# A change to a kernel

A Trainium2 kernel in Tile. Each change is traced through the code before it is run; then its result is given, and at the end why.

## The inputs

From the reference program:

~~~python
D_MODEL = 1024
BATCH = 1
SEQ = 128
DEPTH = 2
DEC_BATCH = 1
DEC_SEQ = 256
PAST_LEN = 128
GRID_W = 64
N_EVEN = (DEPTH + 1) // 2
N_ODD = DEPTH // 2
MLA_HEADS = 8
Q_LORA = 384
KV_LORA = 256
QK_NOPE = 64
QK_ROPE = 32
V_HEAD = 64
CONV_CH = 512
CONV_W = 31
CONV_PAD = CONV_W // 2
GQA_HEADS = 16
GQA_KV_HEADS = 4
GQA_HEAD_DIM = 64
D_FF = 2816
MACARON = 0.5
N_MOD = 9
Q_BLOCK = 128
ROPE_BASE = 10000.0
EPS = 1e-6
IN_A = Q_LORA + KV_LORA + QK_ROPE + 2 * CONV_CH
MIX_A = MLA_HEADS * V_HEAD + CONV_CH
IN_C = (GQA_HEADS + 2 * GQA_KV_HEADS) * GQA_HEAD_DIM
MIX_C = GQA_HEADS * GQA_HEAD_DIM
kernel_name = 'hybrid_mla_conformer_gqa_diffusion_step'
~~~

The reference program's inputs, by name, type and shape:

~~~text
x_prompt: float32 [1, 128, 1024]
x_sample: float32 [1, 256, 1024]
cache_mla_ckv: float32 [1, 1, 128, 256]
cache_mla_krope: float32 [1, 1, 128, 32]
cache_gqa_k: float32 [1, 1, 128, 4, 64]
cache_gqa_v: float32 [1, 1, 128, 4, 64]
c: float32 [1, 1024]
c_ctx: float32 [1024]
g_ff1: float32 [2, 1024]
w_ff1_in: float32 [2, 1024, 5632]
w_ff1_out: float32 [2, 2816, 1024]
g_mix: float32 [2, 1024]
g_ff2: float32 [2, 1024]
w_ff2_in: float32 [2, 1024, 5632]
w_ff2_out: float32 [2, 2816, 1024]
w_mod: float32 [2, 1024, 9216]
b_mod: float32 [2, 9216]
w_in_a: float32 [1, 1024, 1696]
g_q_lora: float32 [1, 384]
w_q_up: float32 [1, 384, 768]
g_kv_lora: float32 [1, 256]
w_kv_up: float32 [1, 256, 1024]
w_dw: float32 [1, 31, 512]
b_dw: float32 [1, 512]
g_conv_ln: float32 [1, 512]
b_conv_ln: float32 [1, 512]
w_out_a: float32 [1, 1024, 1024]
w_in_c: float32 [1, 1024, 1536]
g_q_head: float32 [1, 64]
g_k_head: float32 [1, 64]
w_out_c: float32 [1, 1024, 1024]
g_final: float32 [1024]
~~~

## The kernel

This version passes the check below. Parts that the changes do not touch are left out, as marked.

~~~python
from collections import deque
import concourse.bass as bass
import concourse.tile as tile
from concourse import mybir
F32 = mybir.dt.float32
F32R = mybir.dt.float32r
BF16 = mybir.dt.bfloat16
I32 = mybir.dt.int32
AF = mybir.ActivationFunctionType
ALU = mybir.AluOpType
AX = mybir.AxisListType
PSUM = bass.MemoryType.PSUM
P = 128
D = 1024
ND = D // P
DFF = 2816
NF = DFF // P
NH = NF // 2
T = 384
TL = 256
TC = T - TL
TB = T + 2
UN = 2048
EPS = 1e-6
NRAW = 3
NRAWM = 2
BG1 = 4
BG2 = 8
PN = 2
NPC = 1
EV = 0
PB = (4, 2, 2)
ORD = (0, 1, 2, 3, 4, 5, 6)
FPOS = (4, 3, 2, 1)
NP_A = 0
NP_FFN = 512
NP_MIX = 1024
SEG = ((0, TL, 0), (TL, T, 1))
# ... lines 39 to 46 stand in the diff
class Step:
# ... lines 48 to 58 stand in the diff
    def run(self):
        nc, tc, a = self.nc, self.tc, self.a
        with tc.tile_pool(name="const", bufs=1) as const, \
                tc.tile_pool(name="raw", bufs=NRAW) as rawp, \
                tc.tile_pool(name="split", bufs=2) as splitp, \
                tc.tile_pool(name="tmp", bufs=2) as tmp, \
                tc.tile_pool(name="pmm", bufs=PB[0], space=PSUM) as pmm, \
                tc.tile_pool(name="ptr", bufs=PB[1], space=PSUM) as ptr, \
                tc.tile_pool(name="pax", bufs=PB[2], space=PSUM) as pax:
            self.const, self.rawp, self.splitp, self.tmp = const, rawp, splitp, tmp
            self.pmm, self.ptr, self.pax = pmm, ptr, pax
            self.body()
    def ps_mm(self):
        return self.pmm.tile([P, 512], F32, tag="mm", name="ps_mm")
    def ps_tr(self):
        return self.ptr.tile([P, 512], F32, tag="tr", name="ps_tr")
    def ps_ax(self):
        return self.pax.tile([P, 512], F32, tag="ax", name="ps_ax")
    def tb(self, tag, cols=T, bufs=None, dt=F32):
        return self.tmp.tile([P, cols], dt, tag=tag, name=tag, bufs=bufs)
    def setup(self):
        nc, a, const = self.nc, self.a, self.const
        c = lambda shape, name, dt=F32: const.tile(shape, dt, tag=name, name=name)
        self.vec = c([P, NV], "vec")
        self.cst = c([P, NK], "cst")
        self.X = c([P, ND, T], "X")
        self.Hh = c([P, ND, TB], "Hh", F32R)
        self.Hl = c([P, ND, TB], "Hl", F32R)
        self.R = c([P, T], "R")
        self.ssq = c([P, T], "ssq")
        self.epad = c([P, ND, 32], "epad")
        nc.scalar.dma_start(out=self.vec, in_=a["vec"])
        nc.scalar.dma_start(out=self.cst, in_=a["cst"])
        nc.vector.memset(self.epad, 0.0)
        self.hsel = self.cst[:, K_HSEL:K_HSEL + 2]
        self.one = self.cst[:, K_COL:K_COL + 1]
        self.ident = self.cst[:, K_ID:K_ID + P]
        self.ones = self.cst[:, K_ONE:K_ONE + P]
        nc.scalar.activation(self.epad[:, :, 0:2],
                             self.vec[:, V_C:V_C + 2 * ND].rearrange("p (k c) -> p k c", c=2), AF.Silu)
    def load_e(self):
        self.eb = self.ffnp.tile([P, 2, D], F32, tag="eb", name="eb")
        self.nc.scalar.dma_start(out=self.eb, in_=self.a["cc"].unsqueeze(0).to_broadcast([P, 2, D]))
        self.nc.scalar.activation(self.eb, self.eb, AF.Silu)
# ... lines 103 to 109 stand in the diff
            units = rings[r]
            while loaded[r] < min(n, len(units)):
                s = units[loaded[r]]
                pool = self.rawp if r == "raw" else self.ffnp
# ... lines 114 to 122 stand in the diff
            s.lo = self.splitp.tile([P, UN], F32R, tag="lo", name="wlo")
            n = s.cols
            self.nc.scalar.copy(s.hi[:, :n], s.raw[:, :n])
            m = n - self.npool * n // UN
            for eng, c0, c1 in ((self.nc.gpsimd, m, n), (self.nc.vector, 0, m)):
                if c1 > c0:
                    eng.tensor_tensor(out=s.lo[:, c0:c1], in0=s.raw[:, c0:c1],
                                      in1=s.hi[:, c0:c1].bitcast(F32), op=ALU.subtract)
            done_split.add(id(s))
        consumed = set()
        def retire():
# ... lines 134 to 140 stand in the diff
            for x in steps[i:]:
                if x.ap is not None and x.split:
                    if id(x) not in done_split:
                        if x.raw is None:
                            break
                        split(x)
                        consumed.add(id(x))
                        retire()
                    want += 1
                    if want == 2:
                        break
            if prev is not None and prev.post:
                prev.post()
            if s.mm:
                s.mm(s)
            while self.mid:
# ... lines 157 to 163 stand in the diff
            prev = s
        if prev is not None and prev.post:
            prev.post()
        while self.later:
            due, self.later = self.later, []
            for f in due:
                f()
    def pop_mid(self):
        if self.mid:
            self.mid.pop(0)()
    def pop_bg(self, n):
        for _ in range(n):
# ... lines 176 to 180 left out
            self.bg.insert(1, q) if len(self.bg) else self.bg.append(q)
    def mm3(self, out, hi, lo, rh, rl, start, stop):
        mm = self.nc.tensor.matmul
        mm(out, lhsT=lo, rhs=rh, start=start, stop=False)
        mm(out, lhsT=hi, rhs=rl, start=False, stop=False)
        mm(out, lhsT=hi, rhs=rh, start=False, stop=stop)
    def mod_steps(self, l, v):
        nc = self.nc
        st = {}
        def mm_u(u):
            def mm(s):
                if u == 0:
                    st["ps"] = self.ps_ax()
                ps = st["ps"]
                for kk in range(2):
                    for j in range(4):
                        nc.tensor.matmul(ps[32 * j:32 * j + 32, 0:256],
                                         lhsT=self.epad[:, 2 * u + kk, :],
                                         rhs=s.raw[:, kk * D + 256 * j:kk * D + 256 * j + 256],
                                         start=(u == 0 and kk == 0), stop=(u == 3 and kk == 1),
                                         tile_position=(0, 32 * j))
            return mm
        def post():
            sb = self.tb("g")[:, 0:256]
            nc.scalar.copy(sb, st["ps"][:, 0:256])
            def fin():
                ps = self.ps_ax()
                for h in range(2):
                    nc.tensor.matmul(ps[:, 8 * h:8 * h + 8], lhsT=sb[:, P * h:P * h + P],
                                     rhs=self.cst[:, K_MSEL:K_MSEL + 8], start=True, stop=True)
                m = self.const.tile([P, ND, 2], F32, tag=f"mod{l}_{v}", name=f"mod{l}_{v}")
                o = V_BMOD + (l * 9 + v) * ND
                b = self.vec[:, o:o + ND].rearrange("p (j h) -> p h j", h=2).unsqueeze(3)
                nc.vector.tensor_tensor(out=m.rearrange("p (j h) c -> p h j c", h=2),
                                        in0=ps[:, 0:16].rearrange("p (h j c) -> p h j c", h=2, c=2),
# ... lines 216 to 227 stand in the diff
                for d in range(2):
                    for c in range(2):
                        out = raw[:, d]
                        if c == 0:
                            out = self.ffnp.tile([P, D], BF16, tag="junk", name="junk")
                        nc.vector.scalar_tensor_tensor(out=out, in0=raw[:, d], scalar=1.0, in1=self.eb[:, c],
                                                       op0=ALU.mult, op1=ALU.mult,
                                                       accum_out=st["m"][:, 2 * u + d, c:c + 1])
            return go
        def post():
            m = st["m"]
            o = V_BMOD + (l * 9 + v) * ND
            nc.vector.tensor_tensor(out=m, in0=m, in1=self.vec[:, o:o + ND].unsqueeze(2).to_broadcast([P, ND, 2]),
                                    op=ALU.add)
            self.mod_finish(l, v, m)
        return [Step(self.a["wmt"][l, v, u], UN, False, unit(u), post if u == 3 else None, "rawm") for u in range(4)]
    def mod_finish(self, l, v, m):
        nc = self.nc
        if v in (SC1, SCM, SC2):
            g = {SC1: V_GF1, SCM: V_GMIX, SC2: V_GF2}[v] + l * ND
            nc.vector.scalar_tensor_tensor(
                out=m, in0=m, scalar=1.0,
                in1=self.vec[:, g:g + ND].unsqueeze(2).to_broadcast([P, ND, 2]),
                op0=ALU.add, op1=ALU.mult)
# ... lines 252 to 270 stand in the diff
        if d == 0:
            nc.scalar.activation(self.ssq, self.X[:, d, :], AF.Square)
        else:
            sq = self.tb("sq", 399)[:, :T]
            nc.scalar.activation(sq, self.X[:, d, :], AF.Square)
            nc.gpsimd.tensor_tensor(out=self.ssq, in0=self.ssq, in1=sq, op=ALU.add)
    def sum_r(self):
        ps = self.ps_ax()
        for t in range(3):
            self.nc.tensor.matmul(ps[:, t:t + 1], lhsT=self.ssq[:, t * P:t * P + P], rhs=self.one, start=True, stop=True)
        r = self.tb("r3", 3)
        self.rsqrt(r, ps[:, 0:3], 3, 1.0 / D)
        self.spread(self.R, r)
    def spread(self, out, r):
        ps = self.ps_ax()
        g = r.shape[1] // 3
        n = P // g
        for t in range(3):
            for i in range(g):
                kw = {"tile_position": (0, n * i)} if g > 1 else {}
                self.nc.tensor.matmul(ps[n * i:n * i + n, t * P:t * P + P],
                                      lhsT=r[:, g * t + i:g * t + i + 1].to_broadcast([P, n]), rhs=self.ident,
                                      start=True, stop=True, **kw)
        self.nc.scalar.copy(out, ps[:, :T])
    def rsqrt(self, out, src, n, scale):
        ve = self.nc.vector
        v, w = self.tb("rsv", 16)[:, :n], self.tb("rsw", 16)[:, :n]
        ve.tensor_scalar(out=v, in0=src, scalar1=scale, scalar2=EPS, op0=ALU.mult, op1=ALU.add)
        ve.tensor_scalar(out=out.bitcast(I32), in0=v.bitcast(I32), scalar1=-0.5, scalar2=float(0x5F3759DF),
                         op0=ALU.mult, op1=ALU.add)
        for _ in range(3):
            ve.tensor_tensor(out=w, in0=out, in1=out, op=ALU.mult)
            ve.scalar_tensor_tensor(out=w, in0=w, scalar=-0.5, in1=v, op0=ALU.mult, op1=ALU.mult)
            ve.scalar_tensor_tensor(out=out, in0=w, scalar=1.5, in1=out, op0=ALU.add, op1=ALU.mult)
    def resid(self, d, ps, gate, nxt):
        nc = self.nc
        for s0, s1, c in SEG:
            nc.vector.scalar_tensor_tensor(
# ... lines 309 to 315 stand in the diff
    def ffn(self, l, which, fill_in, fill_out, nxt, before=()):
        nc = self.nc
        wi, wo = self.a["wi"][l, which], self.a["wo"][l, which]
        gkey = (l, (G1, G2)[which])
# ... lines 320 to 341 stand in the diff
                    nc.vector.tensor_copy(ba, pa[:, T:TB])
                    ta = self.tb("ta")
                    nc.vector.tensor_tensor(out=ta, in0=pa[:, :T], in1=self.R, op=ALU.mult)
                    sa = self.tb("sa")
                    for s0, s1, c in SEG:
                        nc.scalar.activation(sa[:, s0:s1], ta[:, s0:s1], AF.Silu, bias=ba[:, c:c + 1])
                    bb = self.tb("bb", 2)
                    nc.vector.tensor_copy(bb, pb[:, T:TB])
                    t2 = self.tb("t2")
                    nc.vector.tensor_tensor(out=t2, in0=pb[:, :T], in1=self.R, op=ALU.mult)
                    g = self.tb("g")
                    for s0, s1, c in SEG:
                        nc.vector.scalar_tensor_tensor(
                            out=g[:, s0:s1], in0=t2[:, s0:s1], scalar=bb[:, c:c + 1], in1=sa[:, s0:s1],
# ... lines 356 to 362 stand in the diff
                        st["p"] = self.ps_mm()
                    hi = s.hi[:, :NH * P].rearrange("p (k m) -> p k m", m=P)
                    lo = s.lo[:, :NH * P].rearrange("p (k m) -> p k m", m=P)
                    for k in range(NH):
                        f = h * NH + k
                        self.mm3(st["p"][:, :T], hi[:, k], lo[:, k], Gh[:, f], Gl[:, f], f == 0, f == NF - 1)
                def post():
                    self.resid(d, st["p"], self.mods[gkey], nxt)
                return Step(wo[d, h], NH * P, True, mm, post if h else None)
            fill = deque(fill_in)
# ... lines 373 to 378 stand in the diff
            steps.extend(fill)
            fill = deque(fill_out)
            n, m = len(fill), 0
            for d in range(ND):
                st = {}
                for h in range(2):
                    steps.append(out_step(d, h, st))
                    while fill and m < (2 * d + h + 1) * n / (2 * ND - 2):
                        steps.append(fill.popleft())
                        m += 1
            steps.extend(fill)
            self.stream(steps)
    def in_unit(self, ap, posts):
        st = {}
        def mm(s):
            ps = [self.ps_mm() for _ in posts]
            st["p"] = ps
            hi = s.hi.rearrange("p (a k m) -> p a k m", a=2, m=P)
            lo = s.lo.rearrange("p (a k m) -> p a k m", a=2, m=P)
            for k in range(ND):
                for i, p in enumerate(ps):
                    self.mm3(p[:, :TB], hi[:, i, k], lo[:, i, k], self.Hh[:, k], self.Hl[:, k],
                             k == 0, k == ND - 1)
                if k == 4:
                    self.pop_mid()
        def post():
            for f, p in zip(posts, st["p"]):
                f(p)
        return Step(ap, UN, True, mm, post)
    def norm_in(self, ps, out):
        nc = self.nc
        b = self.tb("ba", 2)
        nc.vector.tensor_copy(b, ps[:, T:TB])
        t = self.tb("ta")
        nc.vector.tensor_tensor(out=t, in0=ps[:, :T], in1=self.R, op=ALU.mult)
        for s0, s1, c in SEG:
# ... lines 415 to 425 left out
    def attention(self, pool, heads, MXh, MXl, pairs):
        nc = self.nc
        S = {}
# ... lines 429 to 434 left out
                    kw = {"tile_position": (rows.start, 0)} if pairs else {}
# ... lines 436 to 439 left out
        def softmax(h):
            s0, s1 = S.pop(h)
            sc, nsc = heads[h][4], heads[h][5]
# ... lines 443 to 464 left out
        def pv(hs):
            pts = []
            for h in hs:
# ... lines 468 to 470 left out
                ta, tb = self.ps_tr(), self.ps_tr()
# ... lines 472 to 500 left out
    def out_steps(self, w, MXh, MXl, gate, nxt):
        steps = []
        def step(u):
            st = {}
            def mm(s):
                hi = s.hi.rearrange("p (a k m) -> p a k m", a=2, m=P)
                lo = s.lo.rearrange("p (a k m) -> p a k m", a=2, m=P)
                st["p"] = [self.ps_mm(), self.ps_mm()]
                for k in range(ND):
                    for i, p in enumerate(st["p"]):
                        self.mm3(p[:, :T], hi[:, i, k], lo[:, i, k], MXh[:, k], MXl[:, k], k == 0, k == ND - 1)
            def post():
                for i, p in enumerate(st["p"]):
                    self.resid(2 * u + i, p, gate(), nxt)
            return Step(w[u], UN, True, mm, post)
        return [step(u) for u in range(ND // 2)]
    def mixer_a(self, l, fill, nxt):
        nc, a, tc = self.nc, self.a, self.tc
        with tc.tile_pool(name="ma", bufs=1, reuse_waits="tile") as mp:
# ... lines 520 to 526 left out
            with tc.tile_pool(name="map", bufs=1, reuse_waits="tile") as pp:
# ... lines 528 to 541 left out
                def p_cq(i):
                    def f(ps):
# ... lines 544 to 552 left out
                        if i == 2:
                            def sums():
# ... lines 555 to 560 left out
                                sc = float(96) ** -0.5
# ... lines 562 to 567 left out
                    def f(ps):
                        self.norm_in(ps, cat[:, i, P:512])
                        sq = pp.tile([P, T], F32, tag="sqk", name="sqk", bufs=2)
                        nc.scalar.activation(sq, cat[:, i, P:512], AF.Square)
                        kvs.append(sq)
                        if i == 1:
                            self.later.append(ckv_norm)
# ... lines 575 to 598 left out
                    def f(ps):
                        b = self.tb("ba", 2)
                        nc.vector.tensor_copy(b, ps[:, T:TB])
                        t = self.tb("ta")
                        nc.vector.tensor_tensor(out=t, in0=ps[:, :T], in1=self.R, op=ALU.mult)
                        ua[j] = (t, b)
# ... lines 605 to 607 left out
                    def f(ps):
                        b = self.tb("bb", 2)
                        nc.vector.tensor_copy(b, ps[:, T:TB])
                        t = self.tb("t2")
                        nc.vector.tensor_tensor(out=t, in0=ps[:, :T], in1=self.R, op=ALU.mult)
                        g = self.tb("sa")
                        for s0, s1, c in SEG:
                            nc.scalar.activation(g[:, s0:s1], t[:, s0:s1], AF.Sigmoid, bias=b[:, c:c + 1])
                        at, ab = ua[j]
                        for (s0, s1, c), o in zip(SEG, (15, 286)):
                            nc.vector.scalar_tensor_tensor(out=ub[j][:, o:o + s1 - s0], in0=at[:, s0:s1],
                                                           scalar=ab[:, c:c + 1], in1=g[:, s0:s1],
                                                           op0=ALU.add, op1=ALU.mult)
                        taps(j)
# ... lines 622 to 642 left out
                def q_step(u):
                    st = {}
                    def mm(s):
                        hi = s.hi[:, :1536].rearrange("p (h k m) -> p h k m", h=4, m=P)
                        lo = s.lo[:, :1536].rearrange("p (h k m) -> p h k m", h=4, m=P)
                        st["p"] = []
                        for h in range(4):
                            p = self.ps_mm()
                            st["p"].append(p)
                            for k in range(3):
                                self.mm3(p[:, :T], hi[:, h, k], lo[:, h, k], cqh[:, k], cql[:, k], k == 0, k == 2)
                    def post():
                        for h, p in enumerate(st["p"]):
                            nc.vector.tensor_tensor(out=qT[4 * u + h], in0=p[:, :T], in1=ropeq[:, h % 2], op=ALU.mult)
                    return Step(a["wqu"][u], 1536, True, mm, post)
                def kv_step():
                    st = {}
                    def mm(s):
                        hi = s.hi.rearrange("p (k m) -> p k m", k=2)
# ... lines 662 to 681 left out
                def bg(s):
                    post = s.post
                    def f():
                        if post:
                            post()
                        self.pop_bg(BG1)
                    s.post = f
                    return s
                steps = [self.in_unit(w[j], [p_ua(j), p_ub(j)]) for j in range(4)]
# ... lines 691 to 693 left out
                steps = [steps[i] for i in ORD]
# ... lines 695 to 702 left out
            with tc.tile_pool(name="maa", bufs=1, reuse_waits="tile") as ap:
# ... lines 704 to 750 left out
    def mixer_c(self, l, fill, nxt):
        nc, a, tc = self.nc, self.a, self.tc
        with tc.tile_pool(name="mc", bufs=1, reuse_waits="tile") as mp:
# ... lines 754 to 758 left out
            sc = [t1([P, 6], f"sc{i}") for i in range(8)]
# ... lines 760 to 771 left out
            st = {}
# ... lines 773 to 794 left out
                def f(ps):
                    vb = mp.tile([P, T], F32, tag="vb", name="vb", bufs=2)
                    self.norm_in(ps, vb)
                    nc.scalar.dma_start(out=a["o_gv"][i], in_=vb[:, TL:T])
                    def tr():
                        p = self.ps_tr()
                        for t in range(3):
                            nc.tensor.transpose(p[:, t * P:t * P + P], vb[:, t * P:t * P + P], self.ident)
                        nc.vector.tensor_copy(Vt[:, 1:4, i * P:i * P + P],
                                              p[:, 0:T].rearrange("p (a b) -> p a b", b=P))
                    self.later.append(tr)
                return f
            def p_q(i):
                def f(ps):
                    qb = mp.tile([P, T], F32, tag="qb", name="qb", bufs=2)
                    self.norm_in(ps, qb)
                    sq = mp.tile([P, T], F32, tag="sqq", name="sqq", bufs=3)
                    nc.scalar.activation(sq, qb, AF.Square)
                    self.rope(qb[:, :TL], ropeq[:, 0], ropeq[:, 1], SWAP16, qT[i][:, :TL], mp)
                    nc.scalar.activation(qT[i][:, TL:T], qb[:, TL:T], AF.Copy, scale=gq)
                    def sums():
                        ps = self.ps_ax()
                        p = ps[:, 0:6].rearrange("p (h t) -> p h t", t=3)
                        for t in range(3):
                            nc.tensor.matmul(p[:, :, t], lhsT=sq[:, t * P:t * P + P],
                                             rhs=self.hsel, start=True, stop=True)
                        self.rsqrt(sc[i], ps[:, 0:6], 6, 1.0 / 64)
                        nc.vector.tensor_scalar(out=nsc[i], in0=sc[i], scalar1=-0.125, scalar2=None, op0=ALU.mult)
                        nc.vector.tensor_scalar(out=sc[i], in0=sc[i], scalar1=0.125, scalar2=None, op0=ALU.mult)
                    self.later.append(sums)
                return f
            posts = [p_k(0), p_k(1), p_v(0), p_v(1)] + [p_q(i) for i in range(8)]
            steps = []
            fill = list(fill)
            for u in range(6):
                steps.append(self.in_unit(a["wic"][u], posts[2 * u:2 * u + 2]))
                if fill:
                    steps.append(fill.pop(0))
            self.stream(steps + fill)
            heads = []
            for i in range(8):
                for h in range(2):
                    kv = 2 * (i % 2) + h
                    V = lambda kt, kv=kv: Vt[:, kt, 64 * kv:64 * kv + 64]
                    heads.append((qT[i], kT[i % 2], slice(64 * h, 64 * h + 64), V, sc[i][:, 3 * h:3 * h + 3],
                                  nsc[i][:, 3 * h:3 * h + 3], i, h))
            self.attention(mp, heads, MXh, MXl, True)
            self.stream(self.out_steps(a["woc"], MXh, MXl, lambda: self.mods[l, GM], nxt))
# ... lines 843 to 860 stand in the diff
        self.ffn(0, 1, W(0, G2) + W(1, SC1, SH1), W(1, G1, SCM), (1, SH1, SC1))
        self.ffn(1, 0, W(1, SHM, GM, SC2), W(1, SH2), (1, SHM, SCM))
        self.npool = NP_MIX
        self.mixer_c(1, M(1, G2), (1, SH2, SC2))
        self.npool = NP_FFN
        self.ffn(1, 1, [], [], None)
        while self.mid:
            self.mid.pop(0)()
        for d in range(ND):
            y = self.tb("ta")
            nc.vector.scalar_tensor_tensor(out=y, in0=self.X[:, d], scalar=self.v(V_GFIN + d), in1=self.R,
                                           op0=ALU.mult, op1=ALU.mult)
            nc.sync.dma_start(out=a["y"][d], in_=y)
_OUTS = {"y": (ND, P, T), "o_ckv": (2, P, TC), "o_kr": (32, TC), "o_gk": (2, P, TC), "o_gv": (2, P, TC)}
def _rope_tables(np, dim, n=TL, width=64):
# ... lines 876 to 878 left out
    pos = (np.repeat(np.arange(n // width), width), np.tile(np.arange(width), n // width))
    cos, sin = np.zeros((dim, n), np.float32), np.zeros((dim, n), np.float32)
    for r in range(dim):
        ang = pos[r // half].astype(np.float32) * inv[r % q].astype(np.float32)
        cos[r] = np.cos(ang)
        sin[r] = np.sin(ang) * (-1 if r % half < q else 1)
    return cos, sin
def _layout(np, i):
    f = lambda x: np.ascontiguousarray(x, dtype=np.float32)
    i = {k: np.asarray(v) for k, v in i.items()}
    tok = np.concatenate([i["x_sample"][0], i["x_prompt"][0]], 0)
    out = {"x": f(tok.T.reshape(ND, P, T).transpose(1, 0, 2))}
    wi = np.stack([i["w_ff1_in"], i["w_ff2_in"]], 1)
    out["wi"] = f(wi.reshape(2, 2, ND, P, 2, NF, P).transpose(0, 1, 5, 3, 4, 2, 6)).reshape(2, 2, NF, P, UN)
# ... lines 893 to 900 stand in the diff
    col = lambda x: f(x).reshape(-1, P).T
    vec = np.zeros((P, NV), np.float32)
    for l in range(2):
        vec[:, V_GF1 + 8 * l:][:, :8] = col(i["g_ff1"][l])
        vec[:, V_GMIX + 8 * l:][:, :8] = col(i["g_mix"][l])
        vec[:, V_GF2 + 8 * l:][:, :8] = col(i["g_ff2"][l])
        vec[:, V_BMOD + 72 * l:][:, :72] = col(i["b_mod"][l])
    vec[:, V_GFIN:][:, :8] = col(i["g_final"])
    vec[:, V_C:V_C + 16:2] = col(i["c"][0])
    vec[:, V_C + 1:V_C + 16:2] = col(i["c_ctx"])
    vec[:, V_GQL:][:, :3] = col(i["g_q_lora"][0])
    vec[:, V_GKVL:][:, :2] = col(i["g_kv_lora"][0])
    vec[:, V_BDW:][:, :4] = col(i["b_dw"][0])
    vec[:, V_GLN:][:, :4] = col(i["g_conv_ln"][0])
    vec[:, V_BLN:][:, :4] = col(i["b_conv_ln"][0])
    vec[:, V_WDW:][:, :124] = i["w_dw"][0].reshape(31, 4, P).transpose(2, 1, 0).reshape(P, 124)
    vec[:, V_GQH] = np.concatenate([i["g_q_head"][0]] * 2)
    vec[:, V_GKH] = np.concatenate([i["g_k_head"][0]] * 2)
    out["vec"] = vec
    cst = np.zeros((P, NK), np.float32)
    cst[:, K_ID:K_ID + P] = np.eye(P)
    cst[:, K_ONE:K_ONE + P] = 1.0 / D
    cst[:64, K_HSEL] = cst[64:, K_HSEL + 1] = 1.0
# ... lines 924 to 930 stand in the diff
    rq = np.ones((P, 2, T), np.float32)
    for par, r, w in ((0, 64, 96), (1, 32, 0)):
        rq[r:r + 32, par, :TL], rq[w:w + 32, par, :TL], rq[w:w + 32, par, TL:] = ca, sa, 0.0
    out["ropeaq"] = rq
    cc, sc = _rope_tables(np, 64)
    out["ropec"] = f(np.stack([np.concatenate([cc, cc]), np.concatenate([sc, sc])], 1))
    tiles = lambda w: f(w.reshape(-1, P, w.shape[1] // P, P).transpose(2, 1, 0, 3))
    w = i["w_in_a"][0]
    kr = np.concatenate([w[:, 640:672]] * 4, 1)
    u = w[:, 672:].reshape(D, 2, 4, P).transpose(0, 2, 1, 3).reshape(D, 1024)
    w = tiles(np.concatenate([u, w[:, 384:640], kr, w[:, :384]], 1))
    out["wia"] = f(w.reshape(7, 2, P, D).transpose(0, 2, 1, 3)).reshape(7, P, UN)
    w = i["w_q_up"][0].reshape(384, 8, 96)
# ... lines 944 to 950 left out
    out["wqu"] = f(wq.reshape(3, P, 2, 4, P).transpose(2, 1, 3, 0, 4)).reshape(2, P, 1536)
    w = i["w_kv_up"][0].reshape(2, P, 8, 2, 64)
    out["wkvu"] = f(w.transpose(1, 0, 3, 2, 4)).reshape(P, UN)
    pair = lambda w: f(tiles(w).reshape(-1, 2, P, D).transpose(0, 2, 1, 3)).reshape(-1, P, UN)
# ... lines 955 to 957 left out
    q = w[:, :1024].reshape(D, 16, 64)[:, order].reshape(D, 1024)
    out["wic"] = pair(np.concatenate([w[:, 1024:], q], 1))
    out["woc"] = pair(i["w_out_c"][0].reshape(16, 64, D)[order].reshape(D, D))
    out["cckv"] = f(i["cache_mla_ckv"][0, 0].T.reshape(2, P, P).transpose(1, 0, 2))
    out["ckr"] = f(np.concatenate([i["cache_mla_krope"][0, 0].T] * 4))
    out["cgk"] = f(i["cache_gqa_k"][0, 0].reshape(P, 256).T).reshape(2, P, P)
    out["cgv"] = f(i["cache_gqa_v"][0, 0].reshape(P, 256))
    return out
def kernel(**inputs):
    import numpy as np
    import concourse.bacc as bacc
    from concourse.bass_utils import run_bass_kernel_spmd
    arrays = _layout(np, inputs)
    nc = bacc.Bacc("TRN2", target_bir_lowering=False, num_devices=1)
    aps = {k: nc.dram_tensor(k, v.shape, F32, kind="ExternalInput").ap() for k, v in arrays.items()}
    for k, s in _OUTS.items():
        aps[k] = nc.dram_tensor(k, s, F32, kind="ExternalOutput").ap()
    with tile.TileContext(nc) as tc:
        Trunk(nc, tc, aps).run()
    r = run_bass_kernel_spmd(nc, [arrays], core_ids=[0]).results[0]
    y = np.asarray(r["y"]).reshape(D, T).T
    return (np.ascontiguousarray(y[None, TL:]), np.ascontiguousarray(y[None, :TL]),
            np.ascontiguousarray(np.asarray(r["o_ckv"]).reshape(256, TC).T)[None, None],
            np.ascontiguousarray(np.asarray(r["o_kr"]).T)[None, None],
            np.ascontiguousarray(np.asarray(r["o_gk"]).reshape(256, TC).T).reshape(1, 1, TC, 4, 64),
            np.ascontiguousarray(np.asarray(r["o_gv"]).reshape(256, TC).T).reshape(1, 1, TC, 4, 64))
~~~

## The check

Each version is built for the chip and then run in the instruction-level simulator with its race detector on. The run must end, and the outputs must be finite and agree with the reference within bounds. A version can fail by a data race, a semaphore race, a deadlock, NaN or inf, wrong values, a read of memory that it has not written, or a refusal by the build. The simulator fills memory that was never written with NaN and refuses most reads of bytes that still belong to an earlier tile. Tile gives a tile its slot at its first write; tiles of one tag take their slots in the order in which the code first writes them, while other ready work may be reordered; a deadlock over slots is found when the kernel is built.

## Change 1, to the kernel above

~~~diff
--- before.py
+++ after.py
@@ -39,8 +39,8 @@
 V_GF1, V_GMIX, V_GF2, V_GFIN, V_BMOD, V_C = 0, 16, 32, 48, 56, 200
 V_GQL, V_GKVL, V_BDW, V_GLN, V_BLN, V_WDW, V_GQH, V_GKH = 216, 219, 221, 225, 229, 233, 357, 358
 NV = 359
-K_ID, K_ONE, K_HSEL, K_COL, K_MSEL = 0, 128, 256, 258, 259
-NK = 267
+K_ID, K_ONE, K_HSEL, K_COL, K_MSEL, K_GSUM = 0, 128, 256, 258, 259, 267
+NK = 269
 SH1, SC1, G1, SHM, SCM, GM, SH2, SC2, G2 = range(9)
 SWAP8 = [(i // 16) * 16 + (i % 16 + 8) % 16 for i in range(32)]
 SWAP16 = [(i + 16) % 32 for i in range(32)]
@@ -48,11 +48,14 @@
     def __init__(self, ap=None, cols=0, split=True, mm=None, post=None, ring="raw"):
         self.ap, self.cols, self.split, self.mm, self.post, self.ring = ap, cols, split, mm, post, ring
         self.raw = self.hi = self.lo = None
+        self.pos = 1000
+        self.then = None
 class Trunk:
     def __init__(self, nc, tc, a):
         self.nc, self.tc, self.a = nc, tc, a
         self.mods = {}
         self.npool = 0
+        self.early = []
         self.later = []
         self.mid = []
         self.bg = []
@@ -103,7 +106,8 @@
     def v(self, off, n=1):
         return self.vec[:, off:off + n]
     def stream(self, steps):
-        rings = {r: [s for s in steps if s.ap is not None and s.ring == r] for r in ("raw", "rawm")}
+        rings = {r: sorted([s for s in steps if s.ap is not None and s.ring == r], key=lambda s: s.pos)
+                 for r in ("raw", "rawm")}
         depth = {"raw": NRAW, "rawm": NRAWM}
         loaded = {r: 0 for r in rings}
         def dma(r, n):
@@ -114,9 +118,12 @@
                 s.raw = pool.tile([P, UN], F32, tag=r, name=r, bufs=depth[r])
                 self.nc.sync.dma_start(out=s.raw[:, :s.cols], in_=s.ap)
                 loaded[r] += 1
+                if s.then:
+                    s.then()
         used = {r: 0 for r in rings}
-        for r in rings:
-            dma(r, depth[r])
+        i = 0
+        first = min([k for k, s in enumerate(steps) if s.ring == "rawm"], default=0)
+        dma("raw", NRAW)
         done_split = set()
         def split(s):
             s.hi = self.splitp.tile([P, UN], F32R, tag="hi", name="whi")
@@ -134,7 +141,8 @@
             for r, units in rings.items():
                 while used[r] < len(units) and id(units[used[r]]) in consumed:
                     used[r] += 1
-                dma(r, used[r] + depth[r])
+                if r == "raw" or i + 4 >= first:
+                    dma(r, used[r] + depth[r])
         prev = None
         for i, s in enumerate(steps):
             want = 0
@@ -157,7 +165,7 @@
                 self.mid.pop(0)()
             if s.ap is not None and not s.split:
                 consumed.add(id(s))
-                retire()
+            retire()
             due, self.later = self.later, []
             for f in due:
                 f()
@@ -216,12 +224,55 @@
                                         in1=b.to_broadcast([P, 2, 4, 2]), op=ALU.add)
                 self.mod_finish(l, v, m)
             self.later.append(fin)
-        return [Step(self.a["wm"][[(0, SC1), (0, SH1), (0, SH2), (1, G2)].index((l, v)), u], UN, False, mm_u(u), post if u == 3 else None) for u in range(4)]
+        return [Step(self.a["wm"][[(0, SH2), (1, G2)].index((l, v)), u], UN, False, mm_u(u), post if u == 3 else None) for u in range(4)]
+    def start_steps(self):
+        nc = self.nc
+        m = self.const.tile([P, ND, 2, 2], F32, tag="mstart", name="mstart")
+        def step(d):
+            st = {}
+            def mm(s):
+                ps = st["ps"] = self.ps_ax()
+                for kk in range(2):
+                    for j in range(4):
+                        k = 2 * j + kk
+                        nc.tensor.matmul(ps[32 * j:32 * j + 32, 0:256], lhsT=self.epad[:, k, :],
+                                         rhs=s.raw[:, k * 256:k * 256 + 256], start=(kk == 0), stop=(kk == 1),
+                                         tile_position=(0, 32 * j))
+            def post():
+                sb = self.tb("g")[:, 0:256]
+                nc.scalar.copy(sb, st["ps"][:, 0:256])
+                def fin():
+                    ps = self.ps_ax()
+                    for h in range(2):
+                        nc.tensor.matmul(ps[:, 2 * h:2 * h + 2], lhsT=sb[:, P * h:P * h + P],
+                                         rhs=self.cst[:, K_GSUM:K_GSUM + 2], start=True, stop=True)
+                    b = self.vec[:, V_BMOD:V_BMOD + 2 * ND].rearrange("p (v d) -> p d v", v=2)[:, d].unsqueeze(2)
+                    nc.vector.tensor_tensor(out=m[:, d], in0=ps[:, 0:4].rearrange("p (v c) -> p v c", v=2),
+                                            in1=b.to_broadcast([P, 2, 2]), op=ALU.add)
+                    nc.vector.tensor_scalar(out=m[:, d, SC1], in0=m[:, d, SC1], scalar1=1.0,
+                                            scalar2=self.v(V_GF1 + d), op0=ALU.add, op1=ALU.mult)
+                    self.make_h(d, m[:, d, SH1], m[:, d, SC1])
+                    for f in self.early:
+                        if f.hi is not None:
+                            f.upto(f, d + 1)
+                self.later.append(fin)
+            s = Step(self.a["wm0"][d], UN, False, mm, post)
+            s.pos = 2 * d
+            if d < 4:
+                s.then = lambda: load_x(2 * d)
+            return s
+        def load_x(d):
+            nc.sync.dma_start(out=self.X[:, d:d + 2], in_=self.a["x"][:, d:d + 2])
+            for i in range(2):
+                self.square(d + i)
+        return [step(d) for d in range(ND)] + [Step()]
     def mod_ve_steps(self, l, v):
         nc = self.nc
         st = {}
         def unit(u):
             def go(s):
+                if self.eb is None:
+                    self.load_e()
                 if u == 0:
                     st["m"] = self.const.tile([P, ND, 2], F32, tag=f"mod{l}_{v}", name=f"mod{l}_{v}")
                 raw = s.raw.rearrange("p (d k) -> p d k", d=2)
@@ -252,19 +303,16 @@
         elif v in (G1, G2):
             nc.vector.tensor_scalar(out=m, in0=m, scalar1=0.5, scalar2=None, op0=ALU.mult)
         self.mods[l, v] = m
-    def make_h(self, d, l, sh, sc):
-        nc = self.nc
-        gm = self.mods[l, sc]
-        if d == 0:
-            s = self.mods[l, sh]
-            nc.scalar.copy(self.Hh[:, :, T:TB], s)
-            nc.vector.tensor_tensor(out=self.Hl[:, :, T:TB], in0=s,
-                                    in1=self.Hh[:, :, T:TB].bitcast(F32), op=ALU.subtract)
+    def make_h(self, d, sh, gm):
+        nc = self.nc
+        nc.scalar.copy(self.Hh[:, d, T:TB], sh)
+        nc.vector.tensor_tensor(out=self.Hl[:, d, T:TB], in0=sh, in1=self.Hh[:, d, T:TB].bitcast(F32),
+                                op=ALU.subtract)
         for s0, s1, c in SEG:
-            nc.scalar.activation(self.Hh[:, d, s0:s1], self.X[:, d, s0:s1], AF.Copy, scale=gm[:, d, c:c + 1])
+            nc.scalar.activation(self.Hh[:, d, s0:s1], self.X[:, d, s0:s1], AF.Copy, scale=gm[:, c:c + 1])
         for s0, s1, c in SEG:
             nc.vector.scalar_tensor_tensor(
-                out=self.Hl[:, d, s0:s1], in0=self.X[:, d, s0:s1], scalar=gm[:, d, c:c + 1],
+                out=self.Hl[:, d, s0:s1], in0=self.X[:, d, s0:s1], scalar=gm[:, c:c + 1],
                 in1=self.Hh[:, d, s0:s1].bitcast(F32), op0=ALU.mult, op1=ALU.subtract)
     def square(self, d):
         nc = self.nc
@@ -309,7 +357,8 @@
                 out=self.X[:, d, s0:s1], in0=ps[:, s0:s1], scalar=gate[:, d, c:c + 1],
                 in1=self.X[:, d, s0:s1], op0=ALU.mult, op1=ALU.add)
         if nxt is not None:
-            self.make_h(d, *nxt)
+            l, sh, sc = nxt
+            self.make_h(d, self.mods[l, sh][:, d], self.mods[l, sc][:, d])
         self.square(d)
         if d == ND - 1:
             self.mid.append(self.sum_r)
@@ -320,22 +369,24 @@
         steps = list(before)
         with self.tc.tile_pool(name=f"ffn{l}{which}", bufs=1, reuse_waits="tile") as fp:
             self.ffnp = fp
-            self.load_e()
+            self.eb = None
             Gh = fp.tile([P, NF, T], F32R, tag="Gh", name="Gh")
             Gl = fp.tile([P, NF, T], F32R, tag="Gl", name="Gl")
             def in_step(f):
                 st = {}
-                def mm(s):
-                    pa, pb = self.ps_mm(), self.ps_mm()
-                    st["p"] = (pa, pb)
+                def upto(s, n):
+                    if "p" not in st:
+                        st["p"] = (self.ps_mm(), self.ps_mm())
+                        st["k"] = 0
                     hi = s.hi.rearrange("p (a k m) -> p a k m", a=2, m=P)
                     lo = s.lo.rearrange("p (a k m) -> p a k m", a=2, m=P)
-                    for k in range(ND):
-                        for i, p in enumerate((pa, pb)):
+                    for k in range(st["k"], n):
+                        for i, p in enumerate(st["p"]):
                             self.mm3(p[:, :TB], hi[:, i, k], lo[:, i, k], self.Hh[:, k], self.Hl[:, k],
                                      k == 0, k == ND - 1)
                         if k == 4:
                             self.pop_mid()
+                    st["k"] = n
                 def post():
                     pa, pb = st["p"]
                     ba = self.tb("ba", 2)
@@ -356,7 +407,9 @@
                             op0=ALU.add, op1=ALU.mult)
                     nc.scalar.copy(Gh[:, f], g)
                     nc.vector.tensor_tensor(out=Gl[:, f], in0=g, in1=Gh[:, f].bitcast(F32), op=ALU.subtract)
-                return Step(wi[f], UN, True, mm, post)
+                step = Step(wi[f], UN, True, lambda s: upto(s, ND), post)
+                step.upto = upto
+                return step
             def out_step(d, h, st):
                 def mm(s):
                     if h == 0:
@@ -373,6 +426,9 @@
             n, m = len(fill), 0
             for f in range(NF):
                 steps.append(in_step(f))
+                if before and f < 2:
+                    steps[-1].pos = 2 * f + 1
+                    self.early.append(steps[-1])
                 while fill and m < (f + 1) * n / (NF - 3):
                     steps.append(fill.popleft())
                     m += 1
@@ -843,18 +899,12 @@
     def body(self):
         nc, a = self.nc, self.a
         self.setup()
-        nc.sync.dma_start(out=self.X, in_=a["x"])
         M = lambda l, *vs: [s for v in vs for s in self.mod_steps(l, v)]
         W = lambda l, *vs: [s for v in vs for s in self.mod_ve_steps(l, v)]
         for d in range(ND):
             self.square(d)
-        def h0(s):
-            self.sum_r()
-            for d in range(ND):
-                self.make_h(d, 0, SH1, SC1)
-        first = M(0, SC1, SH1) + [Step(), Step(), Step(mm=h0)]
-        self.npool = NP_FFN
-        self.ffn(0, 0, W(0, G1, SCM, SHM), W(0, GM, SC2), (0, SHM, SCM), first)
+        self.sum_r()
+        self.ffn(0, 0, W(0, G1, SCM, SHM), W(0, GM, SC2), (0, SHM, SCM), self.start_steps())
         self.npool = NP_MIX
         self.mixer_a(0, M(0, SH2), (0, SH2, SC2))
         self.npool = NP_FFN
@@ -893,8 +943,10 @@
     wo = np.stack([i["w_ff1_out"], i["w_ff2_out"]], 1)
     out["wo"] = f(wo.reshape(2, 2, 2, NH, P, ND, P).transpose(0, 1, 5, 2, 4, 3, 6)).reshape(2, 2, ND, 2, P, NH * P)
     wm = i["w_mod"].reshape(2, 4, 2, P, 9, D)
-    pe = [(0, SC1), (0, SH1), (0, SH2), (1, G2)]
+    pe = [(0, SH2), (1, G2)]
     out["wm"] = f(np.stack([wm[l, :, :, :, v].transpose(0, 2, 1, 3).reshape(4, P, UN) for l, v in pe]))
+    wm = i["w_mod"][0, :, :2 * D].reshape(ND, P, 2, ND, P)
+    out["wm0"] = f(wm.transpose(3, 1, 0, 2, 4)).reshape(ND, P, UN)
     wm = i["w_mod"].reshape(2, D, 9, 4, 2, P)
     out["wmt"] = f(wm.transpose(0, 2, 3, 5, 4, 1)).reshape(2, 9, 4, P, UN)
     out["cc"] = f(np.stack([i["c"][0], i["c_ctx"]]))
@@ -924,7 +976,7 @@
     cst[:, K_COL] = 1.0
     for j in range(4):
         for c in range(2):
-            cst[32 * j + c, K_MSEL + 2 * j + c] = 1.0
+            cst[32 * j + c, K_MSEL + 2 * j + c] = cst[32 * j + c, K_GSUM + c] = 1.0
     out["cst"] = cst
     ca, sa = _rope_tables(np, 32)
     out["ropea"] = f(np.stack([np.concatenate([ca] * 4), np.concatenate([sa] * 4)], 1))
~~~

### Trace

1. Hunks in order.
   - Constants: adds `K_GSUM = 267`, `NK = 269`.
   - `Step`/`Trunk`: adds `pos`, `then`, `early`.
   - `stream`: sorts each ring by `pos`, calls `s.then()` after a raw DMA, delays ring `rawm` until `i + 4 >= first`, and retires after every step.
   - `mod_steps`: index list cut to two vectors.
   - `start_steps`: tile `mstart` [P,8,2,2] in `const`, eight raw units `wm0[d]`, tag `ax` banks, tag `g`, and `load_x`, which loads `X` in four pairs and squares them.
   - `mod_ve_steps`: `eb` is loaded lazily.
   - `make_h`: takes per-d APs; `resid` follows.
   - `ffn`: `upto` splits the k loop of an in step; the first two in steps get `pos` 1 and 3 and join `early`.
   - `body`: drops the `X` DMA and `h0`, and adds a direct `self.sum_r()`.
   - `_layout`: `pe`, `wm0`, and the `K_GSUM` fill.

2. Constants. `K_GSUM` covers columns 267 and 268, so `NK = 269` fits. `K_MSEL` has 8 columns, 259..266, with no overlap. The chained assignment sets `cst[32j+c, 267+c] = 1`. The matmul with `sb[:, P*h:P*h+P]` as lhsT then yields, per output column, the sum over the four strips of row c. Rows other than 32j+c are weighted by zero. They hold finite values, because `epad` is memset to zero over 32 columns and each strip writes all its 32 rows. This closes.

3. Ring order by hand. Raw sorted: start0(0), in0(1), start1(2), in1(3), start2(4), start3(6), start4(8), ..., start7(14), then the rest at 1000 in stable order. `dma("raw", 3)` loads start0, in0, start1.
   - i=0: the look-ahead finds in0 loaded, splits it and marks it consumed; start0 is not consumed, so `used` stays 0. in1 has `raw` None and the scan breaks. `mm` of start0, then `retire`: used=2, load to 5 (in1, start2).
   - i=1: in1 is split, start0's post runs, `mm` of start1; used=4, load to 7 (start3, start4). The end of the step runs `fin` for d=0.
   
   Could a slot be claimed before its holder is read? Each new load has its predecessor three places back already consumed, so no slot deadlock appears.

4. Split slots. `hi` and `lo` have bufs=2, held by in0 and in1 until they finish. Does the look-ahead ask for a third? `want` reaches 2 at in0 and in1 and breaks. That holds through i=9, so in2 is split only at i=10, when in0's matmuls are all issued. Closed by `if want == 2`.

5. Partial accumulation. `fin` for d=0 calls `f.upto(f, 1)` for in0 and in1; each takes two `mm` banks, 4 in total, equal to `PB[0]`. Trip k=0 has start True; k=7 has stop, in the `fin` run at i=8. Between trips other matmuls go to tag `ax` banks. By the Trainium skill's PSUM page the `first_mm` clear reaches only its own bank, so the partial sums are kept. At i=9 in0's `mm` runs `range(8, 8)`, which is empty. in2 takes its banks at i=11, and in0's post runs at i=10 and frees two in time.

6. Banks of `ax`. A start step holds one bank from its `mm` to its post's copy; `fin` takes a second after that copy. At i=1: start0 holds A, its copy is traced, start1 takes B, and `fin` takes A again. Bufs is 2, so it closes.

7. `wm0` layout. The reshape is (k, p, v, d, m), transposed by (3,1,0,2,4) to (d, p, k, v, m). Unit d thus has, for each k, 256 columns (v, m). `s.raw[:, k*256:...]` with k = 2j+kk matches. P*h selects v=h, and output `2h:2h+2` matches (v, c). The bias view `(v d) -> p d v` picks 8v+d. SH1=0 and SC1=1 index `mstart`. Values agree.

8. `rawm` delay. The first rawm unit's index is at least 10, and `retire` at the end of i = first-4 loads two. Its `go` runs at i=first, with `raw` present. For lists with no rawm, `first` is 0 and the ring is empty. `load_e` runs in `go` before the read of `self.eb`. This closes.

9. `X`. Who writes it before its first read? The old line `nc.sync.dma_start(out=self.X, in_=a["x"])` is gone. The `body` order is now:
   - `self.setup()`, which allocates `X` by `c([P, ND, T], "X")` and writes nothing into it;
   - `for d in range(ND): self.square(d)`, a context line, still there;
   - `self.sum_r()`;
   - `self.ffn(..., self.start_steps())`.
   
   First trip, d=0: `nc.scalar.activation(self.ssq, self.X[:, d, :], AF.Square)` reads 384 columns of `X`. The only writer that could precede it is `load_x`, and that is called from `s.then()` inside `dma` inside `stream`, reached only after `ffn` starts. `start_steps()` itself is also evaluated after the loop and after `sum_r`, and only builds closures. So trips d=0..7 all read `X` with no write recorded.

10. Could scheduling rescue this? Dependencies follow the traced order: the read comes first and `load_x`'s DMA is a later writer, so the DMA becomes a write after read. No edge makes the square wait for it, and the order is fixed the wrong way on every schedule. A tile also gets its slot at its first write, and here the first access is a read.

11. Are the squares in `load_x` enough to repair R? They restart `ssq` at d=0 and accumulate d=1..7 from real data, but no `sum_r` is traced after them until `resid` at d=7 appends one to `mid`. The first FFN's posts use `self.R` from the early `sum_r`. With NaN in `X`, `ssq` is NaN. In `rsqrt` the bit guess may be finite, but `in1=v` multiplies NaN back in, so `R` is NaN, then `ta`, `Gh`, `X` and `y`. Even without the fill, this R would be wrong.

12. `make_h` and `resid`. The `[:, d]` slices give [P,2] and `gm[:, c:c+1]` gives [P,1], which are legal scalars. `Hh[:, d, T:TB]` is written per d before `upto` reads it. This closes.

13. Weighing. The ring, split, bank and layout changes all close. The leftover square loop does not: the very first ScalarE square reads `X`, which nothing has written, on every schedule. NaN in R and the outputs would be the downstream effect if that read were let through. The read of unwritten memory is met first, so the forecast is a failure by that read, with NaN as the second possibility.

Verdict before the run: it reads memory that it has not written, or goes out of bounds (chance of passing: 2 in 100).

### Result

The version read memory that it had not written, or went out of bounds.

~~~text
RuntimeError: Attempt to read data for sbuf tensor X_78 (id: 8) accessed memory that's uninitialized
~~~

## Trying a fix

Step 9 found it: the message's X_78 is tile X, read by the leftover self.square(d) loop in body before any load_x. Step 11 adds that the early self.sum_r() must follow the eight squares. The closing Step() of start_steps comes after them and before R's first reader.

~~~diff
--- before.py
+++ after.py
@@ -266,5 +266,5 @@
             for i in range(2):
                 self.square(d + i)
-        return [step(d) for d in range(ND)] + [Step()]
+        return [step(d) for d in range(ND)] + [Step(mm=lambda s: self.sum_r())]
     def mod_ve_steps(self, l, v):
         nc = self.nc
@@ -902,7 +902,4 @@
         M = lambda l, *vs: [s for v in vs for s in self.mod_steps(l, v)]
         W = lambda l, *vs: [s for v in vs for s in self.mod_ve_steps(l, v)]
-        for d in range(ND):
-            self.square(d)
-        self.sum_r()
         self.ffn(0, 0, W(0, G1, SCM, SHM), W(0, GM, SC2), (0, SHM, SCM), self.start_steps())
         self.npool = NP_MIX
~~~

The last pair of X is loaded and squared at the end of i=1, sum_r runs at i=8, and in0's post first reads R at i=10. At i=8 start7's ax bank has already been copied, so the two tiles of sum_r and the one of fin fit two banks. The main risk is a second fault in the new streaming or partial accumulation that the unwritten read hid. Chance of passing: 88 in 100.

The patched version passed the check.

The run confirms that X, ssq and R now have their writers before their readers; the patched version was not run on a chip. The patch cures the fault and keeps the whole change. `self.sum_r()` need not stand as late as the blank step at i = 8, since the last square is traced at i = 1. A passing check does not show which banks the tiles took.

## Why change 1 failed

The rule that decides the case, that a version can fail by a read of memory that it has not written, is stated with the check. Before the change, `nc.sync.dma_start(out=self.X, in_=a["x"])` stood in front of the square loop in `body`, so each square waited for that load.

A chip would be harmed, as the code settles (not run): the early `sum_r` takes `R` from leftover SBUF bytes, and no other `sum_r` comes before the first FFN multiplies by `self.R`.

The trace in hindsight. The forecast was right, and step 9 decided it.

Step 5, "in2 takes its banks at i=11", is false. Start units and the blank step fill 0 to 8, in0 is 9, a fill unit 10, in1 11 and a fill unit 12 (12 fill units over NF - 3 = 19 give 0.63, then 1.26). So in2 is at i = 13, and the banks freed at i = 10 still suffice.

Step 8, "The first rawm unit's index is at least 10", holds only for the first FFN, where it is 10. In `ffn(0, 1, ...)` and `ffn(1, 0, ...)` `before` is empty, so the first fill unit is at index 1. There `i + 4 >= first` holds at i = 0, and the retire of that step loads the ring in time, so the conclusion stands.

Step 9, "only builds closures", is false: `start_steps` also allocates `mstart`.

The first result settles step 9's read. It leaves step 11's NaN path and stale `R` unshown, since the run stopped first. The patched version has neither, because its `sum_r` follows the eight squares, and its pass bears out that the ring, split and bank changes hold together.

To carry over. When a load moves from the start of a kernel into a callback of a later stage, list every remaining reader of that tile in traced order, and check that each value derived from it is recomputed after the new load and before its first use.
